# A change to a kernel

A Trainium2 kernel in raw Bass. Each change is traced through the code before it is run; then its result is given, and at the end why.

## The inputs

From the reference program:

~~~python
D_MODEL = 2048
BATCH = 1
SEQ = 512
DEPTH = 1
CHUNK = 64
EPS = 1e-6
SSM_WIDTH = D_MODEL // 4
SSM_GROUP = 16
SSM_GROUPS = SSM_WIDTH // SSM_GROUP
SSM_STATE = 64
MLSTM_WIDTH = D_MODEL - SSM_WIDTH
MLSTM_HEADS = 4
MLSTM_HEAD_DIM = MLSTM_WIDTH // MLSTM_HEADS
CONV_WIDTH = 4
PEER_HEADS = 8
PEER_QUERY_DIM = 256
PEER_NKEYS = 128
PEER_TOPK = 16
PEER_EXPERTS = PEER_NKEYS * PEER_NKEYS
PEER_TOKEN_BLOCK = 128
IN_SPLITS = (SSM_WIDTH, MLSTM_WIDTH, MLSTM_WIDTH, MLSTM_HEADS, MLSTM_HEADS, D_MODEL, D_MODEL)
IN_WIDTH = sum(IN_SPLITS)
IN_OFFSETS = tuple(int(o) for o in np.cumsum(IN_SPLITS)[:-1])
kernel_name = 'hybrid_s5_mlstm_peer_block'
~~~

The reference program's inputs, by name, type and shape:

~~~text
x: float32 [1, 512, 2048]
norm1_g: float32 [1, 2048]
w_in: float32 [1, 2048, 7688]
lam_re: float32 [1, 32, 64]
lam_im: float32 [1, 32, 64]
log_dt: float32 [1, 32]
b_re: float32 [1, 32, 64, 16]
b_im: float32 [1, 32, 64, 16]
c_re: float32 [1, 32, 16, 64]
c_im: float32 [1, 32, 16, 64]
d_skip: float32 [1, 512]
w_glu: float32 [1, 512, 4096]
conv_w: float32 [1, 4, 1536]
conv_b: float32 [1, 1536]
w_q: float32 [1, 4, 384, 384]
w_k: float32 [1, 4, 384, 384]
w_v: float32 [1, 4, 384, 384]
b_i: float32 [1, 4]
b_f: float32 [1, 4]
mh_gain: float32 [1, 1536]
mlstm_skip: float32 [1, 1536]
w_mlstm_out: float32 [1, 1536, 2048]
w_out: float32 [1, 2048, 2048]
norm2_g: float32 [1, 2048]
w_query: float32 [1, 2048, 2048]
key1: float32 [1, 8, 128, 128]
key2: float32 [1, 8, 128, 128]
expert_u: float32 [1, 16384, 2048]
expert_v: float32 [1, 16384, 2048]
norm_f_g: float32 [2048]
~~~

## The kernel

This version passes the check below. Parts that the changes do not touch are left out, as marked.

~~~python
from contextlib import ExitStack
import numpy as np
import concourse.bass as bass
from concourse import mybir
ALU = mybir.AluOpType
ACT = mybir.ActivationFunctionType
AX_X = mybir.AxisListType.X
F32 = mybir.dt.float32
F32R = mybir.dt.float32r
I32 = mybir.dt.int32
U32 = mybir.dt.uint32
P = 128
T = 512
D = 2048
KC = D // P
SSM_W, ML_W, HEADS, HD = 512, 1536, 4, 384
SC, MC, HC = SSM_W // P, ML_W // P, HD // P
TB = T // P
STATE, GROUP, GROUPS = 64, 16, 32
PH, NKEY, TOPK = 8, 128, 16
EPS = 1e-6
UNIT = 2048
U_SSM, U_XM, U_Z, U_GA, U_GB = 0, 4, 16, 28, 44
U_GLU, U_QKV, U_YB, U_WO = 60, 68, 76, 92
U_HEAD = 108
U_FILL = U_HEAD + 6 * PH
U_HOT = U_FILL + 4
GROUPS_E = 32
TD = T - P
BLOCKS = TD // 32
N_UP = 4 * GROUPS_E
N_FILL, N_HOT = 4 * PH, 4 * PH + 4
N_PLAIN = N_HOT + 4 * BLOCKS
U_PLAIN = U_HOT + 4 * BLOCKS
U_DOWN = U_FILL + N_UP - N_FILL
EARLY = GROUPS_E
U_PAIR = U_DOWN + 4 * (EARLY - 1)
N_STREAM = U_PAIR + 8 * (GROUPS_E - EARLY) + 4
# ... lines 39 to 45 stand in the diff
LOG2E, LN2_HI, LN2_LO = 1.4426950408889634, 0.693359375, -2.12194440e-4
ROUND = 12582912.0
# ... lines 48 to 50 left out
def build(nc, a, out_d):
    ctx = ExitStack()
    with ctx:
        base = (nc.sbuf_base + 63) // 64 * 64
        room = nc.sbuf_usable_end - base
        def S(name, shape, dt, kb):
            size = 4 * int(np.prod(shape[1:]))
            assert kb * 1024 + size <= room, (name, kb * 1024 + size, room)
            return nc.alloc_sbuf_tensor_at(name, shape, dt, offset=base + int(kb * 1024))
# ... lines 60 to 67 left out
        ident = S("ident", [P, P], F32, 203.75)
# ... lines 69 to 146 left out
        h2 = S("h2", [P, KC, T], F32, 48)
# ... lines 148 to 168 left out
        slot = S("slot", [P, 3, TB, PH, TOPK], F32, 176)
        sgl = S("sgl", [P, 2, T], F32, 192)
# ... lines 171 to 174 left out
        hot_j = S("hot_j", [P, 2, 8, P], F32, 56)
        hot_jg = S("hot_jg", [P, 2, 8, 2, P], F32R, 64)
# ... lines 177 to 183 stand in the diff
        idx_e = S("idx_e", [P, SLOTS], U32, 94)
        gate3 = S("gate3", [P, SLOTS], F32, 94.5)
# ... lines 186 to 192 stand in the diff
        def bank(name):
            return ctx.enter_context(nc.psum_tensor(name, [P, T], F32))
# ... lines 195 to 198 left out
        heads_out = [pv[0], pv[1], st]
        qkv_bank = [mm[0], mm[1], sb_[0], sb_[1], mm[0], mm[1], mm[0], mm[1], mm[0], mm[1]]
# ... lines 201 to 206 stand in the diff
        spill = nc.dram_tensor("spill", (44, P, T), F32).ap()
        xm_d = nc.dram_tensor("xm_d", (MC, 2, P, T), F32R).ap()
        xc_d = nc.dram_tensor("xc_d", (MC, 2, P, T), F32R).ap()
        u_d = nc.dram_tensor("u_d", (SC, 2, P, T), F32R).ap()
        uf_d = nc.dram_tensor("uf_d", (SC, P, T), F32).ap()
        ya_d = nc.dram_tensor("ya_d", (KC, P, T), F32).ap()
        ev_d = nc.dram_tensor("ev_d", (NKEY * NKEY, D), F32).ap()
# ... lines 214 to 219 stand in the diff
        proj_done, proj_free = sem("proj_done"), sem("proj_free")
        vec_in, x_in = sem("vec_in"), [sem(f"x_in{i}") for i in range(4)]
# ... lines 222 to 228 left out
        small_done, chunk_done = sem("small_done"), sem("chunk_done")
# ... lines 230 to 257 left out
        gst_out = [sem("gst_out0"), sem("gst_out1")]
        up_out, up_in = [sem("up_out0"), sem("up_out1")], [sem("up_in0"), sem("up_in1")]
        h2_copied, g_in = sem("h2_copied"), sem("g_in")
        gated_done, acthi_done, actlo_done = sem("gated_done"), sem("acthi_done"), sem("actlo_done")
        v_done, v_free, half_done = sem("v_done"), sem("v_free"), sem("half_done")
        el_in, ac_done, acc_done = sem("el_in"), sem("ac_done"), sem("acc_done")
        gv_in = [sem(f"gv_in{i}") for i in range(3)]
        acct_done, acct_free = sem("acct_done"), sem("acct_free")
        qc_done, qs_done = sem("qc_done"), sem("qs_done")
        gn_in, upn_in = sem("gn_in"), [sem("upn_in0"), sem("upn_in1")]
        ev_out = sem("ev_out")
# ... lines 269 to 277 left out
        def _(sp):
# ... lines 279 to 283 left out
            with sp.Fori(1, U_DOWN // 2) as m:
                for k in range(2):
                    sp.wait_ge(hi_done, 2 * m + k - 1)
                    sp.wait_ge(lo_done, 2 * m + k - 1)
                    sp.dma_start(raw[:, k, :], a["stream"][2 * m + k]).then_inc(raw_in[k], 16)
            gg_src = g_d.rearrange("n i (g j) t -> g i n (j t)", j=8)
            def load_down(g, v):
                sp.wait_ge(hi_done, U_DOWN + 8 * g + v - 1)
                sp.wait_ge(lo_done, U_DOWN + 8 * g + v - 1)
                sp.dma_start(raw[:, v % 2, :], a["stream"][U_DOWN + 8 * g + 4 * (v % 2) + v // 2])\
                    .then_inc(raw_in[v % 2], 16)
            for g in range(GROUPS_D - 1):
                for v in range(8):
# ... lines 297 to 300 left out
                        load_down(0, 2)
                    if v == 0:
# ... lines 303 to 312 stand in the diff
                sp.wait_ge(done, n)
                sp.dma_start(out_d[:, c0:c1, :], fin[:, c0:c1, :]).then_inc(fin_out, 16)
# ... lines 315 to 320 left out
            sp.wait_ge(fin_out, 16 * 6)
        @block.gpsimd
        def _(pool):
            n = [0]
            def step(ins):
                n[0] += 1
                ins.then_inc(pool_step, 1)
                pool.wait_ge(pool_step, n[0])
# ... lines 329 to 478 left out
            def next_lo(m, k):
                nm, nk = (m, 1) if k == 0 else (m + 1, 0)
                pool.wait_ge(hi_done, 2 * nm + nk + 1)
                pool.tensor_tensor(wlo[:, nk, :], raw[:, nk, :], whi[:, nk, :].bitcast(F32), ALU.subtract)\
                    .then_inc(lo_done, 1)
# ... lines 484 to 500 left out
            with pool.Fori(1, PH) as hd:
# ... lines 502 to 504 left out
            next_lo(U_FILL // 2, 0)
# ... lines 506 to 547 stand in the diff
            for d in range(KC - 4):
                add_square(1, d, sqf, d % 2)
            pool.wait_ge(small_done, 3)
# ... lines 551 to 554 left out
        def _(act):
# ... lines 556 to 609 left out
            def mlstm_tile(m, k, first=False):
# ... lines 611 to 616 left out
                act.activation(stage[:, k, :], mm[k][:], ACT.Copy).then_inc(xmhi_done, 1)
                act.activation(xms[:, k, 0, :], mm[k][:], ACT.Copy).then_inc(proj_free, 1)
            mlstm_tile(U_XM // 2, 0, first=True)
            mlstm_tile(U_XM // 2, 1)
            with act.Fori(U_XM // 2 + 1, U_Z // 2) as m:
# ... lines 622 to 624 left out
            for k in range(2):
# ... lines 626 to 631 stand in the diff
            act.wait_ge(ge_sem, 3)
            act.activation(gout[0:HEADS, 2, :], gt[0:HEADS, 0, :], ACT.Exp, scale=-1.0).then_inc(gates_done, 1)
            with act.Fori(U_Z // 2 + 4, U_GA // 2) as m:
# ... lines 635 to 639 left out
            with act.Fori(0, SC) as c:
                for k in range(4):
# ... lines 642 to 644 left out
                    for r in range(2):
# ... lines 646 to 648 left out
                        act.activation(bus[:, r, :], sb_[r][:], ACT.Copy).then_inc(bus_done, 1)
# ... lines 650 to 655 stand in the diff
                act.wait_ge(yg_done, c + 1)
                act.activation(y_hi[:, c, :], dtmp[:, 0, :], ACT.Copy).then_inc(yhi_done, 1)
            act.wait_ge(bk_done, SC)
            act.wait_ge(cm_done, 16)
            act.wait_ge(ylo_done, SC)
            split_hi(U_GLU // 2, 1, (proj_done, O_GLU))
            with act.Fori(0, 4) as q:
                for k in range(2):
                    for b in range(2):
                        act.wait_ge(proj_done, O_GLU + 8 * q + 4 * k + 2 * b + 2)
# ... lines 666 to 671 stand in the diff
                    act.activation(hsq[c], buf[:, c, :], ACT.Square).then_inc(hsq_done, 1)
# ... lines 673 to 675 left out
            def tail_high(h, buf, blocks=range(HC)):
                for c in blocks:
                    met()
                    act.wait_ge(hf_done, 3 * h + c + 1)
                    act.activation(xc_hi[:, 3 * h + c, :], buf[:, c, :], ACT.Copy).then_inc(hfhi_done, 1)
            def head(h):
                def qkv(j):
                    act.wait_ge(proj_done, O_QKV + 10 * h + j + 1)
                    src, scale = qkv_bank[j][:], HD ** -0.5 if 3 <= j < 6 else 1.0
                    dst = q_hi[:, j, :] if j < 3 else k_hi[:, j - 3, :] if j < 6 else v_hi[:, j - 6, :]
                    act.activation(dst, src if j < 6 else src[:, 0:HD], ACT.Copy, scale=scale).then_inc(qkv_hi_done, 1)
                def weights(s):
                    act.wait_ge(en_done, 4 * h + s + 1)
                    act.activation(ex[:, s % 2, 0:T - P * s], ex[:, s % 2, 0:T - P * s], ACT.Exp).then_inc(ex_done, 1)
# ... lines 690 to 716 left out
                split_hi(U_QKV // 2 + h + 1, 1)
# ... lines 718 to 723 stand in the diff
                act.activation(yb_hi[k][:], raw[:, k, 0:ML_W], ACT.Copy).then_inc(hi_done, 1)
            spare_hi(0, s_done, TB * HEADS)
# ... lines 726 to 730 left out
            def merged_high(p, k, split=True):
# ... lines 732 to 735 left out
                act.activation(mg_hi[:, 2 * p + k, :], mt[:, k, :], ACT.Copy).then_inc(mghi_done, 1)
# ... lines 737 to 739 left out
                merged_high(i // 2, i % 2, split=False)
# ... lines 741 to 746 stand in the diff
            def residual_square(p, k):
                act.wait_ge(qsum_done, 2 * p + k)
                act.wait_ge(proj_free, O_WO + 2 * p + k + 1)
                act.activation(sq[:, k, :], h2[:, 2 * p + k, :], ACT.Square).then_inc(sq_done, 1)
            with act.Fori(0, KC // 2 - 1) as p:
# ... lines 752 to 758 left out
            def scaled_high(d):
                act.activation(t_hi[:, d, :], h2[:, d, :], ACT.Copy, scale=g2[:, d:d + 1]).then_inc(ahi_done, 1)
# ... lines 761 to 769 left out
            def norm_high(d):
# ... lines 771 to 776 left out
                act.activation(t_hi[:, d, :], xt[:, d % 2, :], ACT.Copy).then_inc(ahi_done, 1)
            def first_query(k):
                act.wait_ge(qs_done, k + 1)
                act.activation(qq_hi[:, k, :], tq[:, k, :], ACT.Copy).then_inc(qhi_done, 1)
# ... lines 781 to 786 left out
            for d in range(12, KC):
# ... lines 788 to 804 stand in the diff
                    next_hi(m, k, (proj_done, O_UP + 4 * hd) if k == 0 else (qp_done, 2 * hd + 1))
                    act.wait_ge(qp_done, 2 * hd + k + 1)
                    act.wait_ge(sco_done, 2 * hd)
                    act.activation(qq_hi[:, k, :], pv[k][:], ACT.Copy).then_inc(qhi_done, 1)
            def ups(hd, first=False):
# ... lines 810 to 825 left out
            for jj in range(4):
# ... lines 827 to 831 left out
                if jj == 2:
                    for v in range(3):
                        act.wait_ge(tr_done, v + 1)
                        act.activation(gate_hi[:, 0:TD] if v == 0 else slot_t[:, v - 1, 0:TD],
                                       (dn, pv[0], pv[1])[v][:, 0:TD], ACT.Copy).then_inc(trc_done, 1)
            with act.Fori(0, BLOCKS // 2) as r2:
                for s2 in range(2):
                    block_no = 2 * r2 + s2
                    act.wait_ge(gst_out[s2], 16 * r2)
                    for s in range(4):
                        m, n = U_HOT // 2 + 2 * block_no + s // 2, 4 * block_no + s
                        next_hi(m, s % 2, (proj_done, O_UP + N_HOT + n))
                        for b in range(4):
                            act.wait_ge(hot_used, 8 + 4 * n + b + 1)
                            act.activation(gst[:, s2, :, 8 * s + 2 * b:8 * s + 2 * b + 2],
                                           bank_parts[b][:, :, 0, :].rearrange("p t j -> p j t"), ACT.Copy)\
                                .then_inc(gcopy_done, 1)
                        stored_up(N_HOT // 2 + 2 * block_no + s // 2, s % 2)
# ... lines 850 to 889 stand in the diff
                    squares(range(4))
                if v < 7:
                    down_hi(GROUPS_D - 1, v)
# ... lines 893 to 899 stand in the diff
                last_square(d)
            gf = vec[:, V_GF:V_GF + KC]
            root(2)
            for d in range(FIN_V, KC):
                act.activation(hg[:, d - FIN_V, :], h2[:, d, :], ACT.Copy, scale=gf[:, d:d + 1]).then_inc(hg_done, 1)
        @block.vector
        def _(dve):
            n = [0]
            def step(ins):
                n[0] += 1
                ins.then_inc(dve_step, 1)
                dve.wait_ge(dve_step, n[0])
# ... lines 912 to 927 left out
            def next_lo(m, k):
                nm, nk = (m, 1) if k == 0 else (m + 1, 0)
                split_lo(nm, nk)
# ... lines 931 to 1047 left out
            for i in range(1, 9):
                c0, s0 = ptab[:, 0, i - 1, :], ptab[:, 1, i - 1, :]
# ... lines 1050 to 1432 left out
            def top16(one, vals, vo_, io_):
                width = vals.shape[-1]
# ... lines 1435 to 1444 left out
            def picks(one, hd):
                for k in range(2):
                    dve.wait_ge(sco_done, 2 * hd + k + 1)
                    halves = [b[:].rearrange("p (t a j) -> p t a j", t=2, a=2) for b in key_bank[k]]
                    sums = [scs[:, k, h * 2 * NKEY:(h + 1) * 2 * NKEY].rearrange("p (t j) -> p t j", t=2)
# ... lines 1450 to 1495 left out
            dve.tensor_tensor(gate_lo[:, 0:TD], dn[:, 0:TD], gate_hi[:, 0:TD].bitcast(F32), ALU.subtract)\
                .then_inc(glo_done, 1)
            dve.wait_ge(slot_done, 2 * PH)
            gate_g, i_g, j_g = (slot[:, v, TB - 1, :, :].rearrange("p h k -> p (h k)") for v in range(3))
            step(dve.tensor_tensor(idx_f[:, 0, :], iota[:], ident[:], ALU.mult))
# ... lines 1501 to 1514 stand in the diff
            dve.wait_ge(h2_copied, 16)
            lo_cols = gate_lo[:].rearrange("p (n w) -> p n w", w=8)
            def hot_rows(n8, b):
                dve.wait_ge(hot_used, 4 * n8 + 4)
                dve.tensor_tensor(hot_j[:, b, :, :], iota_b, j_cols[:, n8, :].unsqueeze(2).to_broadcast([P, 8, P]),
                                  ALU.is_equal).then_inc(hotj_done, 1)
# ... lines 1521 to 1534 left out
            dve.sem_inc(gps_free, 4)
# ... lines 1536 to 1541 stand in the diff
                    next_lo(m, i % 2)
                    hot_rows(8 * r + i + 1, (i + 1) % 2)
                    gather(8 * r + i, i // 4, i % 4)
            for i in range(8):
                r = BLOCKS // 2 - 1
                next_lo(U_HOT // 2 + 4 * r + i // 2, i % 2)
# ... lines 1548 to 1631 stand in the diff
            for d in range(FIN_V):
                dve.scalar_tensor_tensor(fin[:, d, :], h2[:, d, :], vec[:, V_GF + d:V_GF + d + 1], pv[1][:],
                                         ALU.mult, ALU.mult).then_inc(fin_done, 1)
        @block.tensor
        def _(pe):
            def mm3(out, lh, ll, rh, rl, start, stop):
                pe.matmul(out, lh, rh, start=start, stop=False)
                pe.matmul(out, lh, rl, start=False, stop=False)
                return pe.matmul(out, ll, rh, start=False, stop=stop)
            def w(k, c0, width=P):
                return whi[:, k, c0:c0 + width], wlo[:, k, c0:c0 + width]
            def proj(m, k, o, rh, rl, kc=KC, b=None, c0=0, wait=True):
                if wait:
                    pe.wait_ge(lo_done, 2 * m + k + 1)
# ... lines 1646 to 1937 left out
            with pe.Fori(U_PLAIN // 2, U_DOWN // 2) as m:
                for k in range(2):
                    proj(m, k, O_UP + N_FILL - U_FILL + 2 * m + k, t_hi, t_lo)
            def down(g, v):
                q, h, k = v // 2, v % 2, v % 2
                pe.wait_ge(lo_done, U_DOWN + 8 * g + v + 1)
                if v < 2:
# ... lines 1945 to 1951 stand in the diff
                    if h == 1:
                        last.then_inc(v_done, 1)
                if h == 0:
# ... lines 1955 to 1980 stand in the diff
                last = pe.matmul(pv[0][:], ones[:], sql[:, d, :], start=False, stop=(d == 3))
# ... lines 1982 to 1985 left out
def _stream(i):
# ... lines 1987 to 2002 left out
    down = i["expert_v"][0].reshape(P, GROUPS_E, 4, 4, 512).transpose(1, 3, 0, 2, 4).reshape(4 * GROUPS_E, P, UNIT)
# ... lines 2004 to 2031 left out
def _s5_tables(i):
    b_tab = np.zeros((SC + 1, P, 2, P), np.float32)
    c_tab = np.zeros((P, 2, 16, 32), np.float32)
    for g in range(GROUPS):
        c, k, half = g // 8, g // 2 % 4, g % 2
# ... lines 2037 to 2064 left out
~~~

## The check

Each version is built for the chip and then run in the instruction-level simulator with its race detector on. The run must end, and the outputs must be finite and agree with the reference within bounds. A version can fail by a data race, a semaphore race, a deadlock, NaN or inf, wrong values, a read of memory that it has not written, or a refusal by the build. The simulator fills memory that was never written with NaN and refuses most reads of bytes that still belong to an earlier tile.

## Change 1, to the kernel above

~~~diff
--- before.py
+++ after.py
@@ -39,7 +39,25 @@
 GROUPS_D = GROUPS_E // 2
 SLOTS = PH * TOPK
 FIN_V = 11
-BATCH = 9
+TE = TD - P
+G1 = 10
+G2 = GROUPS_D - G1
+J1 = 8 * G1
+FIRST_COPIES = N_PLAIN // 4
+BATCH1 = 12
+def _counts(total, *parts):
+    starts, at = [], 0
+    for size, times in parts:
+        for _ in range(times):
+            starts.append((at, min(size, total - at)))
+            at += starts[-1][1]
+    assert at == total, at
+    return starts
+SLOTS1 = _counts(SLOTS, (3, N_UP - N_PLAIN - 8 + 4), (2, 4))
+BATCHES1 = _counts(SLOTS, (BATCH1, SLOTS // BATCH1), (SLOTS % BATCH1, 1))
+def _up_count(pairs):
+    return 16 * pairs + 16 * min(pairs, N_PLAIN // 2)
+SLOTS2 = _counts(SLOTS, (7, G1 - 1), (12, G2 - 1), (5, 1))
 O_GLU, O_QKV, O_YB, O_WO, O_UP = 60, 92, 132, 148, 164
 V_G1, V_G2, V_GF, V_DSKIP, V_CW, V_CB, V_GAIN, V_SKIP = 0, 16, 32, 48, 52, 100, 112, 124
 V_LRE, V_LIM, V_LDT, V_BI, V_BF, N_VEC = 136, 152, 168, 184, 185, 186
@@ -177,7 +195,9 @@
         gst = S("gst", [P, 2, P, 32], F32, 160)
         gl = S("gl", [P, 2, TD], F32, 196)
         gg = S("gg", [P, 2, 6144], F32, 80)[:, :, 0:BLOCKS * 256].rearrange("p r (n w) -> p r n w", w=256)
-        actb = S("actb", [P, 2, 11264], F32R, 116)[:, :, 0:16 * TD].rearrange("p r (a j t) -> p r a j t", a=2, t=TD)
+        act_room = S("act_room", [P, 2, 14336], F32R, 92)[:, :, 6144:14336]
+        actb = act_room[:, :, 0:16 * TD].rearrange("p r (a j t) -> p r a j t", a=2, t=TD)
+        acts = act_room[:, :, 0:16 * TE].rearrange("p r (a j t) -> p r a j t", a=2, t=TE)
         idx_f = S("idx_f", [P, 4, SLOTS], F32, 88)
         tok = S("tok", [P, 1], F32, 90)
         idx_v = S("idx_v", [P, 4, SLOTS], U32, 92)
@@ -186,7 +206,16 @@
         el = S("el", [P, SLOTS], F32, 95)
         ac = S("ac", [P, SLOTS], F32, 95.5)
         acc = S("acc", [P, D], F32, 96)
-        gv = [S(f"gv{i}", [P, D], F32, kb) for i, kb in enumerate((140, 148, 184))]
+        gv = [S(f"gv{i}", [P, D], F32, kb) for i, kb in enumerate((140, 148, 156))]
+        gv1 = [S(f"gv1_{i}", [P, D], F32, kb) for i, kb in enumerate((48, 56, 64))]
+        acc1 = S("acc1", [P, D], F32, 164)
+        zero_r = S("zero_r", [P, P], F32R, 199)
+        tok1 = S("tok1", [P, 1], F32, 90.25)
+        idx_v1 = S("idx_v1", [P, SLOTS], U32, 90.5)
+        idx_e1 = S("idx_e1", [P, SLOTS], U32, 91)
+        gate1 = S("gate1", [P, SLOTS], F32, 91.5)
+        el1 = S("el1", [P, SLOTS], F32, 88)
+        ac1 = S("ac1", [P, SLOTS], F32, 88.5)
         sql = S("sql", [P, 4, T], F32, 140)
         hg = S("hg", [P, KC - FIN_V, T], F32, 148)
         fin = S("fin", [P, KC, T], F32, 104)
@@ -201,6 +230,7 @@
         bank_parts = [b[:].rearrange("p (t a j) -> p t a j", t=2, a=2) for b in (pv[0], pv[1], sb_[0], sb_[1])]
         vo = [pv[0], pv[1], sb_[0], sb_[1]]
         vo2 = [vo, [mm[0], mm[1], dn, st]]
+        halves1 = [b[:, TE * i:TE * i + TE] for b in vo2[0] + vo2[1] for i in range(2)]
         key_bank = [[sb_[0], sb_[1]], [dn, st]]
         hsq = (hs[:, 0, :], hs[:, 1, :], hs2[:])
         eqs = (eq[:], cand[:].rearrange("p b k a -> p (b k) a"))
@@ -214,6 +244,7 @@
         gates_d = nc.dram_tensor("gates_d", (3, HEADS, T), F32).ap()
         h2_d = nc.dram_tensor("h2_d", (P, KC, T), F32).ap()
         up_d = nc.dram_tensor("up_d", (N_UP, P, T), F32).ap()
+        up1_d = nc.dram_tensor("up1_d", (N_PLAIN, P, P), F32).ap()
         g_d = nc.dram_tensor("g_d", (BLOCKS, P, P, 32), F32).ap()
         raw_in = [sem("raw_in0"), sem("raw_in1")]
         hi_done, lo_done = sem("hi_done"), sem("lo_done")
@@ -303,10 +334,12 @@
                         sp.wait_ge(proj_done, O_UP + N_UP)
                         if g:
                             sp.wait_ge(gated_done, 8 * g)
-                        sp.dma_start(gg[:, (g + 1) % 2, :, :], gg_src[g + 1]).then_inc(gn_in, 16)
+                        nb = BLOCKS if g + 1 >= G1 else TE // 32
+                        sp.dma_start(gg[:, (g + 1) % 2, 0:nb, :], gg_src[g + 1][:, 0:nb, :]).then_inc(gn_in, 16)
                     sp.wait_ge(actlo_done, 8 * g + v + 7)
-                    sp.wait_ge(up_out[v % 2], 64 * g + 16 * (v // 2) + 80)
-                    sp.dma_start(gl[:, v % 2, :], up_d[8 * g + 8 + v, :, 0:TD]).then_inc(upn_in[v % 2], 16)
+                    sp.wait_ge(up_out[v % 2], _up_count(4 * g + v // 2 + 5))
+                    nt_ = TD if g + 1 >= G1 else TE
+                    sp.dma_start(gl[:, v % 2, 0:nt_], up_d[8 * g + 8 + v, :, 0:nt_]).then_inc(upn_in[v % 2], 16)
             for v in range(8):
                 load_down(GROUPS_D - 1, v)
             def store(done, c0, c1, n):
@@ -506,42 +539,70 @@
             indices(PH - 1)
             for jj in (1, 2, 3):
                 next_lo((U_FILL + jj) // 2, jj % 2)
+            ups_flat = up_d.rearrange("n p (t o) -> (n p t) o", o=1)
+            ups1_flat = up1_d[0:J1].rearrange("n p (t o) -> (n p t) o", o=1)
+            gg_src = g_d.rearrange("n i (g j) t -> g i n (j t)", j=8)
+            def activations1(b):
+                s0, size = BATCHES1[b]
+                for s in range(s0, s0 + size):
+                    pool.indirect_dma_start(el1[:, s:s + 1], None, ups1_flat,
+                                            bass.IndirectOffsetOnAxis(ap=idx_e1[:, s:s + 1], axis=0)).then_inc(el_in, 16)
+            def rows1(s):
+                if s >= 3:
+                    pool.wait_ge(acc_done, s - 2)
+                pool.indirect_dma_start(gv1[s % 3][:], None, ev_d,
+                                        bass.IndirectOffsetOnAxis(ap=idx_v1[:, s:s + 1], axis=0),
+                                        bounds_check=J1 * P - 1, oob_is_err=False).then_inc(gv_in[s % 3], 16)
+            def load_up(n, k):
+                pool.wait_ge(up_out[k], _up_count(n // 2 + 1))
+                pool.dma_start(gl[:, k, 0:TE], up_d[n, :, 0:TE]).then_inc(up_in[k], 16)
+            pool.wait_ge(small_done, 2)
+            for k in range(2):
+                pool.wait_ge(up_out[k], _up_count(J1 // 2))
+            activations1(0)
             pool.wait_ge(hot_used, 8 + 16 * BLOCKS)
-            pool.dma_start(h2[:], h2_d).then_inc(h2_copied, 16)
             for b in range(2):
                 pool.wait_ge(gst_out[b], 16 * (BLOCKS // 2))
-            gg_src = g_d.rearrange("n i (g j) t -> g i n (j t)", j=8)
-            pool.dma_start(gg[:, 0, :, :], gg_src[0]).then_inc(g_in, 16)
-            def load_up(n, k):
-                pool.wait_ge(up_out[k], 16 * (n // 2) + 16)
-                pool.dma_start(gl[:, k, :], up_d[n, :, 0:TD]).then_inc(up_in[k], 16)
-            for v in range(8):
-                if v >= 2:
-                    pool.wait_ge(actlo_done, v - 1)
-                load_up(v, v % 2)
+            pool.wait_ge(ev_out, 16 * N_UP)
+            for s in range(3):
+                rows1(s)
+            pool.dma_start(gg[:, 0, 0:TE // 32, :], gg_src[0][:, 0:TE // 32, :]).then_inc(g_in, 16)
+            next_batch = {s0 + 3: b + 1 for b, (s0, _) in enumerate(BATCHES1[:-1])}
+            next_load = {SLOTS1[N_UP - N_PLAIN - 9 + v][0] + 3: v for v in range(8)}
+            for s in range(3, SLOTS):
+                if s in next_batch:
+                    pool.wait_ge(ac_done, next_batch[s])
+                    activations1(next_batch[s])
+                if s in next_load:
+                    v = next_load[s]
+                    if v >= 2:
+                        pool.wait_ge(actlo_done, v - 1)
+                    load_up(v, v % 2)
+                rows1(s)
+            pool.wait_ge(acc_done, SLOTS)
+            pool.dma_start(h2[:], h2_d).then_inc(h2_copied, 16)
             pool.wait_ge(proj_done, O_UP + N_UP)
-            pool.wait_ge(small_done, 2)
-            pool.wait_ge(ev_out, 16 * N_UP)
-            ups_flat = up_d.rearrange("n p (t o) -> (n p t) o", o=1)
             def activations(b):
-                for s in range(BATCH * b, min(BATCH * (b + 1), SLOTS)):
+                s0, size = SLOTS2[b]
+                for s in range(s0, s0 + size):
                     pool.indirect_dma_start(el[:, s:s + 1], None, ups_flat,
                                             bass.IndirectOffsetOnAxis(ap=idx_e[:, s:s + 1], axis=0)).then_inc(el_in, 16)
             def rows(s):
                 if s >= 3:
-                    pool.wait_ge(acc_done, s - 2)
+                    pool.wait_ge(acc_done, SLOTS + s - 2)
                 pool.indirect_dma_start(gv[s % 3][:], None, ev_d,
                                         bass.IndirectOffsetOnAxis(ap=idx_v[:, 0, s:s + 1], axis=0))\
                     .then_inc(gv_in[s % 3], 16)
             for s in range(3):
                 rows(s)
             for k in range(2):
-                pool.wait_ge(up_out[k], 16 * (N_UP // 2))
+                pool.wait_ge(up_out[k], _up_count(N_UP // 2))
             activations(0)
+            next_batch = {s0 + 3: b + 1 for b, (s0, _) in enumerate(SLOTS2[:-1])}
             for s in range(3, SLOTS):
-                if s % BATCH == 3:
-                    pool.wait_ge(ac_done, s // BATCH + 1)
-                    activations(s // BATCH + 1)
+                if s in next_batch:
+                    pool.wait_ge(ac_done, len(BATCHES1) + next_batch[s])
+                    activations(next_batch[s])
                 rows(s)
             pool.wait_ge(gated_done, N_UP)
             pool.memset(sq_sum[:], 0.0).then_inc(qsum_done, 1)
@@ -626,6 +687,10 @@
                 spilled(U_Z // 2, k, ACT.Sigmoid)
             act.wait_ge(ge_sem, 1)
             act.activation(gt[0:HEADS, 2, :], gt[0:HEADS, 1, :], ACT.Exp, scale=-1.0).then_inc(ge_sem, 1)
+            ev_dst = ev_d.rearrange("(g i j) (q c) -> g q i j c", i=P, j=4, q=4)
+            def gather_rows(g, q):
+                act.dma_start(ev_dst[g, q], a["stream"][U_DOWN + 4 * g + q].rearrange("i (j c) -> i j c", j=4))\
+                    .then_inc(ev_out, 16)
             with act.Fori(U_Z // 2 + 1, U_Z // 2 + 4) as m:
                 for k in range(2):
                     spilled(m, k, ACT.Sigmoid)
@@ -650,6 +715,7 @@
                     if k:
                         spilled(m, 0, ACT.Sigmoid)
                     spilled(m, 1, ACT.Sigmoid)
+                    gather_rows(FIRST_COPIES + c, k)
                 act.wait_ge(yp_done, c + 1)
                 act.activation(dtmp[:, 0, :], dtmp[:, 0, :], ACT.Gelu_apprx_tanh).then_inc(yg_done, 1)
                 met()
@@ -666,6 +732,7 @@
                         act.wait_ge(proj_free, O_GLU + 8 * q + 4 * k + 2 * b - 2)
                         act.activation(sgt[:, b, :], (mm, pv)[b][1][:], ACT.Sigmoid).then_inc(sg_done, 1)
                     split_hi(U_GLU // 2 + q + 1, k, (proj_done, O_GLU + 8 * q + 4 * k + 4))
+                    gather_rows(FIRST_COPIES + SC + q, k)
             def tail_squares(h, buf):
                 for c in range(HC):
                     act.wait_ge(hc_done, 3 * h + c + 1)
@@ -718,6 +785,8 @@
             act.wait_ge(proj_done, O_QKV)
             for h in range(HEADS):
                 head(h)
+                for i in (2 * h, 2 * h + 1):
+                    gather_rows(*((GROUPS_E - 1, i - 4) if i >= 4 else (GROUPS_E - 3 + i // 2, i % 2)))
             def spare_hi(k, done, n):
                 act.wait_ge(raw_in[k], 16 * (U_YB // 2 + 1) + 16)
                 act.wait_ge(done, n)
@@ -741,6 +810,7 @@
             with act.Fori(2, KC // 2) as p:
                 for k in range(2):
                     merged_high(p, k)
+                    gather_rows(FIRST_COPIES + SC - 2 + p, 2 + k)
             act.wait_ge(key_in, 16)
             act.wait_ge(mglo_done, KC)
             act.activation(key_hi, key_raw[:], ACT.Copy).then_inc(khi_done, 1)
@@ -788,17 +858,15 @@
                 norm_high(d)
             for k in range(2):
                 first_query(k)
-            ev_dst = ev_d.rearrange("(g i j) (q c) -> g q i j c", i=P, j=4, q=4)
-            def gather_rows(g, q):
-                act.dma_start(ev_dst[g, q], a["stream"][U_DOWN + 4 * g + q].rearrange("i (j c) -> i j c", j=4))\
-                    .then_inc(ev_out, 16)
-            def stored_up(half, k):
+            def stored_up(half, k, plain=False):
                 n = 2 * half + k
                 act.wait_ge(proj_done, O_UP + n + 1)
-                act.wait_ge(up_out[k], 16 * half)
+                act.wait_ge(up_out[k], 8 * N_PLAIN + 16 * half if plain else 32 * half)
                 act.activation(sgl[:, k, :], mm[k][:], ACT.Gelu_apprx_tanh).then_inc(proj_free, 1)
                 act.wait_ge(proj_free, O_UP + n + 1)
                 act.dma_start(up_d[n], sgl[:, k, :]).then_inc(up_out[k], 16)
+                if not plain:
+                    act.dma_start(up1_d[n], sgl[:, k, TE:TD]).then_inc(up_out[k], 16)
             def queries(hd):
                 m = U_HEAD // 2 + 3 * hd
                 for k in range(2):
@@ -850,40 +918,40 @@
                         gather_rows(N_HOT // 4 + block_no, s)
                     act.wait_ge(gps_free, 4 + 16 * block_no + 16)
                     act.dma_start(g_d[block_no], gst[:, s2, :, :]).then_inc(gst_out[s2], 16)
-            def act_high(par, v, n):
+            def act_high(par, v, n, wide):
                 act.wait_ge(gated_done, n + 1)
-                act.activation(actb[:, par, 0, v, :], gl[:, v % 2, :], ACT.Copy).then_inc(acthi_done, 1)
+                dst, width = (actb, TD) if wide else (acts, TE)
+                act.activation(dst[:, par, 0, v, :], gl[:, v % 2, 0:width], ACT.Copy).then_inc(acthi_done, 1)
             with act.Fori(0, (U_DOWN - 8 - U_PLAIN) // 4) as r:
                 for s in range(4):
                     m, k = U_PLAIN // 2 + 2 * r + s // 2, s % 2
                     next_hi(m, k, (proj_done, O_UP + N_FILL - U_FILL + 2 * m + k))
-                    stored_up(m - (U_FILL - N_FILL) // 2, k)
-                    gather_rows(N_PLAIN // 4 + r, s)
+                    stored_up(m - (U_FILL - N_FILL) // 2, k, plain=True)
             for v in range(8):
                 m, k = U_DOWN // 2 - 4 + v // 2, v % 2
                 next_hi(m, k, (proj_done, O_UP + N_FILL - U_FILL + 2 * m + k))
-                stored_up(m - (U_FILL - N_FILL) // 2, k)
-                gather_rows(GROUPS_E - 2 + v // 4, v % 4)
-                act_high(1, v, v)
+                stored_up(m - (U_FILL - N_FILL) // 2, k, plain=True)
+                act_high(1, v, v, False)
             def down_hi(g, v):
-                if v % 2 == 1:
-                    act.wait_ge(half_done, 4 * g + v // 2 + 1)
+                if g < G1 or (g == G1 and v == 0):
+                    if 8 * g + v:
+                        act.wait_ge(half_done, 8 * g + v)
+                elif v % 2 == 1:
+                    act.wait_ge(half_done, 8 * G1 + 4 * (g - G1) + v // 2 + 1)
                 else:
-                    act.wait_ge(v_done, 16 * g + 2 * v)
+                    act.wait_ge(v_done, 16 * (g - G1) + 2 * v)
                 split_hi((U_DOWN + v + 1) // 2 + 4 * g, (v + 1) % 2)
             act.wait_ge(proj_done, O_UP + N_UP)
-            with act.Fori(0, GROUPS_D - 1) as g:
+            for g in range(GROUPS_D - 1):
                 for v in range(8):
                     down_hi(g, v)
                     met()
-                    if v == 0:
-                        act.wait_ge(v_done, 16 * g)
-                    act_high(g % 2, v, 8 * g + 8 + v)
+                    act_high(g % 2, v, 8 * g + 8 + v, g + 1 >= G1)
             def squares(chunks):
                 for d in chunks:
                     act.wait_ge(qsum_done, KC + 1 + d)
-                    act.wait_ge(acct_free, d // 4 + 1)
-                    act.wait_ge(v_free, 8 + 16 * (GROUPS_D - 1) + d + 1)
+                    act.wait_ge(acct_free, 4 + d // 4 + 1)
+                    act.wait_ge(v_free, 8 + 16 * (G2 - 1) + d + 1)
                     act.activation(sqf[:, d % 2, :], h2[:, d, :], ACT.Square).then_inc(sq_done, 1)
             for v in range(8):
                 if v == 5:
@@ -893,7 +961,7 @@
                 if v == 6:
                     squares(range(4, 8))
             def last_square(d):
-                act.wait_ge(v_free, 8 + 16 * (GROUPS_D - 1) + d + 1)
+                act.wait_ge(v_free, 8 + 16 * (G2 - 1) + d + 1)
                 act.activation(sql[:, d - 12, :], h2[:, d, :], ACT.Square).then_inc(sql_done, 1)
             squares(range(8, 12))
             for d in range(12, KC):
@@ -1501,14 +1569,16 @@
             step(dve.tensor_reduce(tok[:], idx_f[:, 0, :], AX_X, ALU.add))
             step(dve.tensor_scalar(tok[:], tok[:], float(TD), None, ALU.add))
             step(dve.scalar_tensor_tensor(idx_f[:, 0, :], j_g, float(NKEY), i_g, ALU.mult, ALU.add))
-            dve.scalar_tensor_tensor(idx_e[:], idx_f[:, 0, :], float(T), tok[:].to_broadcast([P, SLOTS]),
-                                     ALU.mult, ALU.add)
-            step(dve.tensor_scalar(idx_f[:, 1, :], j_g, 1.5, 0.25, ALU.subtract, ALU.mult))
-            step(dve.tensor_scalar(idx_f[:, 1, :], idx_f[:, 1, :], ROUND, None, ALU.add))
-            step(dve.tensor_scalar(idx_f[:, 1, :], idx_f[:, 1, :], -ROUND, None, ALU.add))
-            step(dve.scalar_tensor_tensor(idx_f[:, 2, :], idx_f[:, 1, :], 508.0, j_g, ALU.mult, ALU.add))
-            dve.scalar_tensor_tensor(idx_v[:, 0, :], i_g, 4.0, idx_f[:, 2, :], ALU.mult, ALU.add)
-            dve.tensor_copy(gate3[:], gate_g).then_inc(small_done, 1)
+            step(dve.scalar_tensor_tensor(idx_e[:], idx_f[:, 0, :], float(T), tok[:].to_broadcast([P, SLOTS]),
+                                          ALU.mult, ALU.add))
+            def row_index(out, i_s, j_s):
+                step(dve.tensor_scalar(idx_f[:, 1, :], j_s, 1.5, 0.25, ALU.subtract, ALU.mult))
+                step(dve.tensor_scalar(idx_f[:, 1, :], idx_f[:, 1, :], ROUND, None, ALU.add))
+                step(dve.tensor_scalar(idx_f[:, 1, :], idx_f[:, 1, :], -ROUND, None, ALU.add))
+                step(dve.scalar_tensor_tensor(idx_f[:, 2, :], idx_f[:, 1, :], 508.0, j_s, ALU.mult, ALU.add))
+                step(dve.scalar_tensor_tensor(out, i_s, 4.0, idx_f[:, 2, :], ALU.mult, ALU.add))
+            row_index(idx_v[:, 0, :], i_g, j_g)
+            step(dve.tensor_copy(gate3[:], gate_g))
             i_cols, j_cols = (slot_t[:, v, :].rearrange("p (n w) -> p n w", w=8) for v in range(2))
             g_cols = gate_hi[:].bitcast(F32).rearrange("p (n w) -> p n w", w=8)
             iota_b = iota[:].unsqueeze(1).to_broadcast([P, 8, P])
@@ -1536,6 +1606,15 @@
             dve.wait_ge(glo_done, 1)
             dve.wait_ge(lo_done, U_HOT + 1)
             hot_rows(0, 0)
+            gate_1, i_1, j_1 = (slot[:, v, TB - 2, :, :].rearrange("p h k -> p (h k)") for v in range(3))
+            step(dve.tensor_scalar(tok1[:], tok[:], -float(TD), None, ALU.add))
+            step(dve.tensor_scalar(idx_f[:, 3, :], j_1, float(J1 - 1), None, ALU.min))
+            step(dve.scalar_tensor_tensor(idx_f[:, 0, :], idx_f[:, 3, :], float(NKEY), i_1, ALU.mult, ALU.add))
+            step(dve.scalar_tensor_tensor(idx_e1[:], idx_f[:, 0, :], float(P), tok1[:].to_broadcast([P, SLOTS]),
+                                          ALU.mult, ALU.add))
+            row_index(idx_v1[:], i_1, j_1)
+            step(dve.tensor_tensor(idx_f[:, 0, :], j_1, idx_f[:, 3, :], ALU.is_equal))
+            dve.tensor_tensor(gate1[:], idx_f[:, 0, :], gate_1, ALU.mult).then_inc(small_done, 1)
             with dve.Fori(0, BLOCKS // 2 - 1) as r:
                 for i in range(8):
                     m = U_HOT // 2 + 4 * r + i // 2
@@ -1548,84 +1627,110 @@
                 if i < 7:
                     hot_rows(8 * r + i + 1, (i + 1) % 2)
                 gather(8 * r + i, i // 4, i % 4)
-            def gate(par, v, n):
-                g3 = gl[:, v % 2, :].rearrange("p (n t) -> p n t", n=BLOCKS)
-                dve.tensor_tensor(g3, g3, gg[:, par, :, :].rearrange("p n (j t) -> p n j t", j=8)[:, :, v, :],
+            def gate(par, v, n, wide):
+                nb = BLOCKS if wide else TE // 32
+                g3 = gl[:, v % 2, 0:32 * nb].rearrange("p (n t) -> p n t", n=nb)
+                dve.tensor_tensor(g3, g3, gg[:, par, 0:nb, :].rearrange("p n (j t) -> p n j t", j=8)[:, :, v, :],
                                   ALU.mult).then_inc(gated_done, 1)
-            def act_low(par, v, n):
+            def act_low(par, v, n, wide):
+                dst, width = (actb, TD) if wide else (acts, TE)
                 dve.wait_ge(acthi_done, n + 1)
-                dve.tensor_tensor(actb[:, par, 1, v, :], gl[:, v % 2, :], actb[:, par, 0, v, :].bitcast(F32),
+                dve.tensor_tensor(dst[:, par, 1, v, :], gl[:, v % 2, 0:width], dst[:, par, 0, v, :].bitcast(F32),
                                   ALU.subtract).then_inc(actlo_done, 1)
             def down_lo(g, v):
                 split_lo((U_DOWN + v + 1) // 2 + 4 * g, (v + 1) % 2)
             def add_down(g, q):
                 for b in range(4):
-                    dve.wait_ge(v_done, 16 * g + 4 * q + b + 1)
+                    dve.wait_ge(v_done, 16 * (g - G1) + 4 * q + b + 1)
                     dve.tensor_tensor(h2[:, 4 * q + b, 0:TD], h2[:, 4 * q + b, 0:TD], vo2[q % 2][b][:, 0:TD],
                                       ALU.add).then_inc(v_free, 1)
-            def weigh(s, b, fill, first=False):
-                dve.wait_ge(gv_in[b], 16 * fill)
-                if first:
-                    dve.tensor_scalar(acc[:], gv[b][:], ac[:, 0:1], None, ALU.mult).then_inc(acc_done, 1)
+            def add_first(q):
+                dve.wait_ge(half_done, 8 * (G1 - 1) + 2 * q + 2)
+                for b in range(4):
+                    ins = dve.tensor_tensor(h2[:, 4 * q + b, 0:TE], h2[:, 4 * q + b, 0:TE], halves1[4 * q + b], ALU.add)
+                    if b % 2 == 1:
+                        ins.then_inc(v_free, 1)
+            FILLS1 = [(SLOTS + 2 - b) // 3 for b in range(3)]
+            def weigh(s, early):
+                buf, sum_, col_, base, fills = (gv1, acc1, ac1, 0, 0) if early else (gv, acc, ac, SLOTS, FILLS1[s % 3])
+                dve.wait_ge(gv_in[s % 3], 16 * (fills + s // 3 + 1))
+                if s == 0:
+                    dve.tensor_scalar(sum_[:], buf[0][:], col_[:, 0:1], None, ALU.mult).then_inc(acc_done, 1)
                 else:
-                    dve.wait_ge(acc_done, s)
-                    dve.scalar_tensor_tensor(acc[:], gv[b][:], ac_cols[:, s, :], acc[:], ALU.mult, ALU.add)\
+                    dve.wait_ge(acc_done, base + s)
+                    dve.scalar_tensor_tensor(sum_[:], buf[s % 3][:], col_[:, s:s + 1], sum_[:], ALU.mult, ALU.add)\
                         .then_inc(acc_done, 1)
-            def weights(s0, n, upto):
-                dve.wait_ge(el_in, 16 * upto)
-                dve.tensor_tensor(ac[:, bass.ds(s0, n)], el[:, bass.ds(s0, n)], gate3[:, bass.ds(s0, n)], ALU.mult)\
+            def weights1(b):
+                s0, size = BATCHES1[b]
+                dve.wait_ge(el_in, 16 * (s0 + size))
+                dve.tensor_tensor(ac1[:, s0:s0 + size], el1[:, s0:s0 + size], gate1[:, s0:s0 + size], ALU.mult)\
                     .then_inc(ac_done, 1)
-            ac_cols = ac[:].rearrange("p (s o) -> p s o", o=1)
-            def down_group(g, slots, peeled=False):
-                if slots:
-                    dve.wait_ge(gn_in, 16 * g + 16)
-                    weights(BATCH * (g - 1), BATCH, BATCH * g)
-                    dve.wait_ge(ac_done, g)
+                dve.wait_ge(ac_done, b + 1)
+            def weights(b):
+                s0, size = SLOTS2[b]
+                dve.wait_ge(el_in, 16 * (SLOTS + s0 + size))
+                dve.tensor_tensor(ac[:, s0:s0 + size], el[:, s0:s0 + size], gate3[:, s0:s0 + size], ALU.mult)\
+                    .then_inc(ac_done, 1)
+                dve.wait_ge(ac_done, len(BATCHES1) + b + 1)
+            def early_slots(i):
+                for s in range(SLOTS1[i][0], SLOTS1[i][0] + SLOTS1[i][1]):
+                    for b, (s0, _) in enumerate(BATCHES1):
+                        if s == s0:
+                            weights1(b)
+                    weigh(s, True)
+            def add_gathered(n, t0):
+                for b in range(4):
+                    dve.wait_ge(acct_done, 4 * n + b + 1)
+                    dve.tensor_tensor(h2[:, 4 * b:4 * b + 4, t0:t0 + P], h2[:, 4 * b:4 * b + 4, t0:t0 + P],
+                                      vo2[0][b][:].rearrange("p (d t) -> p d t", t=P), ALU.add).then_inc(acct_free, 1)
+            def down_group(g):
+                s0, size = SLOTS2[g - 1] if g else (0, 0)
                 for v in range(8):
                     down_lo(g, v)
-                    if v == 0 and not slots:
+                    if v == 0:
                         dve.wait_ge(gn_in, 16 * g + 16)
                     dve.wait_ge(upn_in[v % 2], 64 * g + 16 * (v // 2) + 16)
-                    gate((g + 1) % 2, v, 8 * g + 8 + v)
-                    act_low(g % 2, v, 8 * g + 8 + v)
-                    if v % 2 == 1:
+                    gate((g + 1) % 2, v, 8 * g + 8 + v, g + 1 >= G1)
+                    act_low(g % 2, v, 8 * g + 8 + v, g + 1 >= G1)
+                    if g == G1 and v == 3:
+                        add_gathered(0, TE)
+                    if v % 2 == 1 and g == G1 - 1:
+                        add_first(v // 2)
+                    if v % 2 == 1 and g >= G1:
                         add_down(g, v // 2)
-                    if slots:
-                        for c in (range(2) if v == 0 else range(v + 1, v + 2)):
-                            weigh(BATCH * (g - 1) + c, c % 3, 3 * (g - 1) + c // 3 + 1, peeled and c == 0)
-            with dve.Fori(U_PLAIN // 2, U_DOWN // 2 - 4) as m:
-                for k in range(2):
-                    next_lo(m, k)
+                    if v == 0 and size:
+                        weights(g - 1)
+                    for s in range(s0 + size * v // 8, s0 + size * (v + 1) // 8):
+                        weigh(s, False)
+            dve.tensor_scalar(zero_r[:], ident[:], 0.0, None, ALU.mult)
+            for b in range(2):
+                dve.wait_ge(gst_out[b], 16 * (BLOCKS // 2))
+            for i in range(N_UP - N_PLAIN - 8):
+                next_lo(U_PLAIN // 2 + i // 2, i % 2)
+                early_slots(i)
             dve.wait_ge(g_in, 16)
             for v in range(8):
                 next_lo(U_DOWN // 2 - 4 + v // 2, v % 2)
                 dve.wait_ge(up_in[v % 2], 16 * (v // 2) + 16)
-                gate(0, v, v)
-                act_low(1, v, v)
+                gate(0, v, v, False)
+                act_low(1, v, v, False)
+                early_slots(N_UP - N_PLAIN - 8 + v)
             dve.wait_ge(h2_copied, 32)
-            down_group(0, False)
-            down_group(1, True, peeled=True)
-            with dve.Fori(2, GROUPS_D - 1) as g:
-                down_group(g, True)
-            def add_gathered():
-                for b in range(4):
-                    dve.wait_ge(acct_done, b + 1)
-                    dve.tensor_tensor(h2[:, 4 * b:4 * b + 4, TD:T], h2[:, 4 * b:4 * b + 4, TD:T],
-                                      vo2[0][b][:].rearrange("p (d t) -> p d t", t=P), ALU.add).then_inc(acct_free, 1)
-            last = BATCH * (GROUPS_D - 2)
+            for g in range(GROUPS_D - 1):
+                down_group(g)
+            last, size = SLOTS2[-1]
             for v in range(8):
                 if v < 7:
                     down_lo(GROUPS_D - 1, v)
                 if v == 0:
-                    weights(last, SLOTS - last, SLOTS)
-                    dve.wait_ge(ac_done, GROUPS_D - 1)
+                    weights(len(SLOTS2) - 1)
                     for s in range(last, SLOTS):
-                        weigh(s, s % 3, s // 3 + 1)
-                if v == 2:
-                    add_gathered()
+                        weigh(s, False)
+                if v == 3:
+                    add_gathered(1, TD)
                 if v % 2 == 1:
                     add_down(GROUPS_D - 1, v // 2)
-            dve.wait_ge(v_free, 8 + 16 * GROUPS_D)
+            dve.wait_ge(v_free, 8 + 16 * G2)
             norm_scale(2, pv[0])
             dve.sem_inc(small_done, 1)
             step(dve.tensor_scalar(pv[1][:], rs[:], 1.0, None, ALU.mult))
@@ -1945,7 +2050,7 @@
                     pe.wait_ge(actlo_done, 8 * g + 4 * v + 4)
                 for b in range(4):
                     if h == 0:
-                        pe.wait_ge(v_free, 16 * g + 4 * q + b + 1)
+                        pe.wait_ge(v_free, 16 * (g - G1) + 4 * q + b + 1)
                     for jj in range(4):
                         last = mm3(vo2[q % 2][b][:, 0:TD], *w(k, 512 * jj + P * b), actb[:, (g + 1) % 2, 0, 4 * h + jj, :],
                                    actb[:, (g + 1) % 2, 1, 4 * h + jj, :], h == 0 and jj == 0, h == 1 and jj == 3)
@@ -1955,26 +2060,54 @@
                     last.then_inc(half_done, 1)
             pe.wait_ge(gps_free, 4 + 16 * BLOCKS)
             pe.wait_ge(glo_done, 1)
-            pe.sem_inc(v_free, 8)
-            with pe.Fori(0, GROUPS_D - 1) as g:
+            def first_down(g, v, first=False, final=False):
+                q, h, k = v // 2, v % 2, v % 2
+                pe.wait_ge(lo_done, U_DOWN + 8 * g + v + 1)
+                if v < 2:
+                    pe.wait_ge(actlo_done, 8 * g + 4 * v + 4)
+                for b in range(4):
+                    if first and h == 0 and b % 2 == 0:
+                        pe.matmul((vo2[0] + vo2[1])[2 * q + b // 2][:].rearrange("p (r c) -> p r c", r=4), zero_r[:],
+                                  zero_r[:].unsqueeze(1).to_broadcast([P, 4, P]), start=True, stop=False)
+                    for jj in range(4):
+                        last = mm3(halves1[4 * q + b], *w(k, 512 * jj + P * b), acts[:, (g + 1) % 2, 0, 4 * h + jj, :],
+                                   acts[:, (g + 1) % 2, 1, 4 * h + jj, :], False,
+                                   final and h == 1 and jj == 3 and b % 2 == 1)
+                last.then_inc(half_done, 1)
+            for v in range(8):
+                if v == 4:
+                    pe.wait_ge(proj_free, O_UP + N_UP)
+                first_down(0, v, first=True)
+            with pe.Fori(1, G1 - 1) as g:
                 for v in range(8):
-                    if v == 2:
-                        pe.wait_ge(proj_free, O_UP + N_UP)
+                    first_down(g, v)
+            for v in range(8):
+                first_down(G1 - 1, v, final=True)
+            def gathered(n, sums):
+                pe.wait_ge(acc_done, SLOTS * (n + 1))
+                for b in range(4):
+                    pe.wait_ge(v_free, 8 + 16 * n * (G2 - 1) + b + 1)
+                    for d in range(4):
+                        last = pe.transpose(vo2[0][b][:, P * d:P * d + P],
+                                            sums[:, P * (4 * b + d):P * (4 * b + d) + P], ident[:])
+                    last.then_inc(acct_done, 1)
+            for v in range(8):
+                if v == 3:
+                    gathered(0, acc1)
+                if v == 4:
+                    pe.wait_ge(acct_free, 4)
+                down(G1, v)
+            with pe.Fori(G1 + 1, GROUPS_D - 1) as g:
+                for v in range(8):
                     down(g, v)
             for v in range(8):
-                if v == 2:
-                    pe.wait_ge(acc_done, SLOTS)
-                    for b in range(4):
-                        pe.wait_ge(v_free, 8 + 16 * (GROUPS_D - 1) + b + 1)
-                        for d in range(4):
-                            last = pe.transpose(vo2[0][b][:, P * d:P * d + P],
-                                                acc[:, P * (4 * b + d):P * (4 * b + d) + P], ident[:])
-                        last.then_inc(acct_done, 1)
+                if v == 3:
+                    gathered(1, acc)
                 if v == 4:
-                    pe.wait_ge(acct_free, 4)
+                    pe.wait_ge(acct_free, 8)
                 down(GROUPS_D - 1, v)
             pe.wait_ge(qsum_done, (KC + 1) + 1 + KC - 4)
-            pe.wait_ge(v_free, 8 + 16 * (GROUPS_D - 1) + 12)
+            pe.wait_ge(v_free, 8 + 16 * (G2 - 1) + 12)
             pe.matmul(pv[0][:], ones[:], sq_sum[:], start=True, stop=False)
             for d in range(4):
                 pe.wait_ge(sql_done, d + 1)
~~~

### Trace

1. The hunks in order.
- Constants: TE=256, G1=10, G2=6, J1=80, FIRST_COPIES=21, BATCH1=12, three slot tables, `_up_count`; `BATCH` goes.
- SBUF: `actb` moves, `acts` is laid over it, `gv[2]` goes to 156, and `gv1`, `acc1`, `zero_r`, `tok1`, `idx_v1`, `idx_e1`, `gate1`, `el1`, `ac1` are new.
- PSUM: `halves1`, sixteen half banks. DRAM: `up1_d`.
- SP: narrow or wide `gg` and `gl` loads, new `up_out` counts.
- Pool: an early gather pass for token block 2; h2 reloads after it.
- ACT: expert copies issued earlier, a second store in `stored_up`, new waits in `down_hi`, `act_high` loses its `v_done` wait.
- DVE: second index set, early slots, `add_first`, `add_gathered` twice.
- PE: `first_down` accumulates ten groups; `sem_inc(v_free, 8)` goes; `gathered` runs twice.

2. Table totals. N_UP=128, N_PLAIN=84, U_DOWN=252. SLOTS1 is 3×40+2×4=128 in 44 parts, used as 36+8. BATCHES1 is 12×10+8, 11 parts. SLOTS2 is 7×9+12×5+5=128 in 15 parts: `SLOTS2[g-1]` for g=1..14 and the last. The asserts hold.

3. Do the moved copies still cover every group? The c loop gives 21–24, all q. GLU gives 25–28, q 0,1. Merged p=2..7 gives group 23+p=25..30, q 2,3. Heads give 29 and 30 with q 0,1, and 31 with q 0..3. That is 16+8+12+8=44, what the removed calls gave, so `ev_out` still ends at 16·128. The largest stream unit is 379 of 380.

4. `up_out`. Pairs below 42 store twice (+32), later ones once. `32 * half` and `8*84 + 16*half` both equal everything issued before on that k (1344 at half 42). `_up_count` agrees. Each `stored_up` waits for all earlier stores, so no later DMA can fill a count early. `up1_d[n]` has n≤83, and Pool reads only `up1_d[0:J1]` after `_up_count(40)`, so ACT's writes of 80–83 lie outside.

5. SBUF in KiB. acts: 116–132 and 172–188; actb: 116–140 and 172–196; gl 196–199; zero_r 199–199.5; ident from 203.75. gv 140–164, acc1 164–172. The slack of `act_room` up to 204 is never accessed. gst is 160–192: DVE waits both `gst_out` before the first early slot, Pool before its rows. sgl (192–196) meets actb r1 only at g=9, long after Pool's `_up_count(64)` fed `el`. Wide gg r0 is 80–92, over el1, ac1, idx_v1, idx_e1 and gate1; its first load is g+1=10 behind `gated_done` 72, after every early slot on DVE. What else sits at 199 is left out.

6. Could gst half 1 (176–192) overwrite `slot` (176–182), now read after `hot_rows(0, 0)`? ACT writes half 1 at block 1, behind `hot_used`, which needs `hot_rows` issued later on DVE's in-order queue. Closed.

7. Index math. Row = 512·(j//4)+4i+j%4; j<80 gives at most 10239 = `J1 * P - 1`. el1 index is (j·128+i)·128+t, under 2^24, j clamped to 79. `gate1` is zeroed for j≥80. Skipped gathers leave old bytes in gv1 (48–72), under the written h2, hot_j and hot_jg; finite times zero is zero. Later users of 48–56 are left out. Clamped experts of block 2 come through groups g≥10, which are wide: each pair is counted once. `el1` overlays `idx_f[0]`, whose last reader is the `gate1` op that increments `small_done`.

8. Early pass by hand. Pool s=3: `ac_done` 1 comes from DVE slot 0, whose 12 elements are loaded. At s=15, `ac_done` 2 is made at slot 12, with rows to 14 issued. `next_load` gives s=108,111,114,117,120,123,125,127. Before s=108 rows through 107 are issued, so DVE finishes i=35 and waits on `up_in` for v=0, which is issued at 108. For v=4 (s=120), `actlo_done` 3 and `acc_done` 117 are met after v=2. For v=7 (s=127), row 126 wants `acc_done` 124, met after v=5. No cycle. h2 reloads over gv1 only after `acc_done` 128.

9. Late pass. FILLS1 is 43, 43, 42; `weigh` adds them to `gv_in` and uses base 128. Pool waits `ac_done` 11+b+1 at s0+3, made by `weights(b)` at g=b+1, v=0; its elements were requested a group earlier. Batches never share an in-flight `el_in` count.

10. PSUM. For g=0 and even v, a zero matmul with `start=True` covers 512 columns of banks 2q and 2q+1; all later ones use `start=False`. The PSUM page of the Trainium skill says the first clears the bank's bits and later writes add where bits are set, so both halves of a bank can stay open. The first half never gets `stop`; the same page says that flag has no effect. mm banks (v=4) follow the `proj_free` wait; pv and sb follow `gps_free`. zero_r is written ahead of DVE's `actlo_done`, which PE waits for.

11. Who replaces `sem_inc(v_free, 8)`? `add_first` increments at odd b: bank 2q+b//2 gives count bank+1, eight in all. `down(G1)` waits `4*q+b+1`, exactly those banks. `add_first` waits `half_done` 72+2q+2, PE's v=2q+1 in group 9.

12. Is the removed `v_done` wait in ACT covered? `act_high(g%2)` overwrites what group g-1 read. `down_hi(g, 0)` before it waits `half_done` 8g for g≤10 (80 at G1) and `v_done` 16(g-10) later. Closed. For weights, `half_done` 8g+v means v-1 has finished.

13. `gathered(0)` at G1, v=3: `v_free` 9..12 come from `add_down(G1,0)` at DVE v=1. DVE's `add_gathered` at v=3 precedes `add_down(1)`, which needs PE v=3, queued after the transposes. PE v=4 waits `acct_free` 4. The last group repeats it with 88+b+1 and 8. ACT squares wait 4+d//4+1 and 88+d+1. All reachable.

14. Weighing. No printed line shows a fault. Riskiest is the new actb/acts overwrite, closed by `act.wait_ge(half_done, 8 * g + v)`; next the unwritten gv1 rows, whose old finite values the zero gate keeps out of the sum. Unseen buffers near 199 and the final squares remain a modest risk. The forecast is a pass.

Verdict before the run: it passes the check (chance of passing: 72 in 100).

### Result

The version failed with a data race.

~~~text
RaceCondition: Single-core race (core 0)
READ(h2_136) without proper synchronization with prior op WRITE(h2_136) which is DVE instruction #2946, but this READ is only synchronized with DVE instructions through #2943.
Prior Instruction I-10839 : DVE TensorTensor wait:S[acct_done]>=2 out=[dt.float32@h2_136_set+2304:[[8192, 128], [512, 4], [1, 128]]] in=[dt.float32@h2_136_set+2304:[[8192, 128], [512, 4], [1, 128]], dt.float32@pv1_set:[[512, 128], [1, 512]]] op=AluOpType.add  update:S[acct_free]++1
Current Instruction I-10845 : DVE TensorTensor wait:S[v_done]>=5 out=[dt.float32@h2_136_set+2048:[[8192, 128], [1, 384]]] in=[dt.float32@h2_136_set+2048:[[8192, 128], [1, 384]], dt.float32@mm0_set:[[512, 128], [1, 384]]] op=AluOpType.add  update:S[v_free]++1
~~~

## Trying a fix

The message names two DVE instructions. The prior one writes `h2` from offset 2304 = 4·512 + 256: `add_gathered(0, TE)` with b=1, chunks 4 to 7, columns 256 to 383. The current one reads from offset 2048 for 384 columns: `add_down(G1, 1)` with b=0, chunk 4. The change placed `add_gathered(0, TE)` at g=10, v=3, just before it, and TE:TD lies inside 0:TD. `v_done` 5 concerns PE's matmuls only, and nothing waits for `acct_free` on DVE. The last wait, in `act_low`, likely covers instructions up to the `gate`, #2943. The repair must wait for the gathered adds. One wait at the end of `add_gathered` covers chunks 4 to 7. The second call writes TD:T, outside `add_down`, and gets the wait too.

~~~diff
--- before.py
+++ after.py
@@ -1684,4 +1684,5 @@
                     dve.tensor_tensor(h2[:, 4 * b:4 * b + 4, t0:t0 + P], h2[:, 4 * b:4 * b + 4, t0:t0 + P],
                                       vo2[0][b][:].rearrange("p (d t) -> p d t", t=P), ALU.add).then_inc(acct_free, 1)
+                dve.wait_ge(acct_free, 4 * n + 4)
             def down_group(g):
                 s0, size = SLOTS2[g - 1] if g else (0, 0)
~~~

The wait sees `acct_free` 4 or 8, counts reached by DVE's own adds issued just before it, so it cannot deadlock, and no later increment is needed. All writes of `add_gathered` are then complete before `add_down` reads columns 0 to 383. `add_first` writes are older than several groups' waits. The remaining risk is a later fault that this one hid: the last groups, the final squares, buffers near 199 KiB in left-out lines, or wrong values. Chance of passing: 83 in 100.

The patched version passed the check.

The run confirms that the wait at the end of `add_gathered` cures the reported race; the patched version was not run on a chip. No part of the change is taken back. The wait after the second call is more order than `add_down` needs. "older than several groups' waits" is wrong: `add_first` runs in group 9 and `add_down` reads its chunks in group 10, one group later.

## Why change 1 failed

The rule comes from the message and from the VectorE page of the Trainium skill, which says the DRAIN does not make a same-engine read-after-write safe: for the check, the reader needs a wait or an explicit drain that proves the write has finished. Before the change, the only gathered add wrote `TD:T`, outside the `0:TD` of `add_down`, so the columns themselves protected these lines.

Harm on a chip is unclear (not run): two DVE adds, b=2 and b=3, lie between the pair, and the page measured one intervening op as enough, without making it a guarantee.

The trace in hindsight. Step 13 visited the place and stopped short, though its sentence is true: "DVE's `add_gathered` at v=3 precedes `add_down(1)`". It used DVE issue order only to rule out a deadlock and never asked whether the two touch the same bytes or whether the first had finished. Writing out the columns of both calls would have shown the overlap. Following `v_done` back to PE's v=3, ahead of `pe.wait_ge(acct_free, 4)` at v=4, would have shown that it proves nothing about the adds; chunks 8 to 15 are covered because PE's later matmuls come after that wait. Step 14's "No printed line shows a fault" was therefore false: it ranked the `actb`/`acts` overwrite as riskiest and missed the h2 columns. The forecast of a pass was wrong, and the patched version differs by one wait. Steps 2 and 3 hold on recount.

To carry over. When a DVE op that writes a buffer is given a new column range, compare that range with the next DVE ops on the buffer. Where they overlap, find a wait or an explicit drain that proves its completion; order on the queue is not enough for the check.
